# A change to a kernel

A Trainium2 kernel in raw Bass. Each change is traced through the code before it is run; then its result is given, and at the end why.

## The inputs

From the reference program:

~~~python
D_MODEL = 1024
BATCH = 1
SEQ = 512
DEPTH = 2
GRID_W = 64
CTX_LEN = 256
MIX_WIDTH = D_MODEL
NA_HEADS = 6
NA_HEAD_DIM = 64
NA_WIDTH = NA_HEADS * NA_HEAD_DIM
NA_WIN_H = 8
NA_WIN_W = 16
NA_QBLOCK = 16
NA_STRIP = NA_QBLOCK + NA_WIN_W
DIFF_HEADS = 4
DIFF_QK_DIM = 48
DIFF_V_DIM = 2 * DIFF_QK_DIM
DIFF_WIDTH = DIFF_HEADS * DIFF_V_DIM
DIFF_QBLOCK = 128
ROPE_BASE = 10000.0
CONV_WIDTH = MIX_WIDTH - NA_WIDTH - DIFF_WIDTH
CONV_TAPS = 31
COL_SPLITS = (NA_WIDTH, NA_WIDTH, DIFF_WIDTH, DIFF_WIDTH,
              NA_WIDTH, NA_WIDTH, DIFF_WIDTH, DIFF_WIDTH,
              CONV_WIDTH, CONV_WIDTH, CONV_WIDTH)
IN_COLS = 4 * NA_WIDTH + 4 * DIFF_WIDTH + 3 * CONV_WIDTH
EPS = 1e-6
NEG_INF = -1e30
CHUNK = 64
NORM_EPS = 1e-6
FFN_HALF = 0.5
D_FF = 2816
A_HEAD_DIM = 64
A_WIDTH = D_MODEL // 2
A_HEADS = A_WIDTH // A_HEAD_DIM
W_LORA = 64
A_LORA = 64
G_LORA = 128
GN_EPS = 64e-5
A_PROJ = 3 * A_WIDTH + W_LORA + A_LORA + G_LORA
B_WIDTH = D_MODEL // 2
B_BLOCKS = 8
def setup_inputs(seed=0):
    out = dict(first_inputs(seed))
    for name, value in second_inputs(seed + 1).items():
        if name != "x":
            out[name + "_2"] = value
    return out
def setup_inputs(seed=0):
    import zlib
    import numpy as np
    out = dict(_drawn_inputs(seed))
    spreads = {}
    factors = {'na_rpb': 8.0,
     'diff_lq1': 3.847,
     'diff_lk1': 3.18,
     'conv_b': 3.907,
     'conv_ln_b': 6.978,
     'l0_k_k_2': 34.151,
     'l0_k_a_2': 4.872,
     'l0_lnx_b_2': 5.23,
     'l0_gate_a_b_2': 8.0,
     'l0_gate_x_b_2': 8.0,
     'l0_ffn2_post_g_2': 3.397,
     'l1_ffn1_post_g_2': 3.596,
     'l1_ffn2_pre_g_2': 3.256,
     'l1_ffn2_post_g_2': 4.622,
     'l1_mix_post_g_2': 3.031}
    for name, (base, spread) in spreads.items():
        noise = np.random.default_rng([zlib.crc32(name.encode()), seed]).standard_normal(out[name].shape)
        drawn = base * np.exp(spread * noise) if base else spread * noise
        out[name] = __import__('jax').numpy.asarray(drawn.astype(out[name].dtype))
    for name, factor in factors.items():
        out[name] = (out[name] * factor).astype(out[name].dtype)
    return out
~~~

## The kernel

This version passes the check below. Parts that the changes do not touch are left out, as marked.

~~~python
import itertools
import math
from contextlib import ExitStack
import numpy as np
import concourse.bass as bass
from concourse import mybir
P = 128
D = 1024
DT = D // P
T = 512
TC = 256
TA = T + TC
# ... lines 13 to 16 left out
WIN_H, WIN_W = 8, 16
DF_HEADS, DF_QK = 4, 48
DF_V = 2 * DF_QK
# ... lines 20 to 29 left out
HD = 64
CH = 128
NCH = T // CH
LEVELS = [1, 2, 4, 8, 16, 32, 64]
SB_HEADS = 16
EPS = 1e-6
# ... lines 36 to 55 left out
    at, out = 0, {}
# ... lines 57 to 61 left out
CONSTS, N_CONST = {}, 0
# ... lines 63 to 111 left out
    def sig(self, name, *event, by=1):
        if name not in self.sems:
            self.sems[name] = self.new("s_" + name)
        self.count[name] = self.count.get(name, 0) + by
        self.latest = (self.sems[name], self.count[name])
        if event:
            self.value[event] = self.latest
        return self.sems[name], by
    def also(self, *event):
        self.value[event] = self.latest
    def at(self, *event):
        return self.value[event] if self.final else (None, 0)
    def last(self):
        return self.latest
# ... lines 126 to 128 left out
    def wait_ge(self, sem, value):
        if self.final and self.reached.get(id(sem), 0) < value:
            self.reached[id(sem)] = value
            self.e.wait_ge(sem, value)
class Mute:
    def then_inc(self, sem, by):
        return self
# ... lines 136 to 142 stand in the diff
    ALU = mybir.AluOpType
    ACT = mybir.ActivationFunctionType
    X_AXIS = mybir.AxisListType.X
    ADD, SUB, MUL, MAX = ALU.add, ALU.subtract, ALU.mult, ALU.max
    ctx = ExitStack()
    with ctx:
        def sb(name, shape, dtype=f32):
            return ctx.enter_context(nc.sbuf_tensor(name, shape, dtype))
        counts = Counts(lambda name: ctx.enter_context(nc.semaphore(name)))
        sig, also, at, last = counts.sig, counts.also, counts.at, counts.last
# ... lines 153 to 164 left out
        psum = ctx.enter_context(nc.psum_tensor("banks", [P, 4096], f32))
        banks = [psum[:, 512 * i:512 * i + 512] for i in range(8)]
        def C(name, rows=P):
# ... lines 168 to 173 left out
        class Area:
            made = 0
            def __init__(self, start=None):
                self.at = work_at if start is None else start
                self.end = (h_at + 4 * 2 * DT * TA) if start is not None and start < work_at else work_at + 4 * WORK
            def take(self, *shape, dtype=f32):
                Area.made += 1
                t = nc.alloc_sbuf_tensor_at(f"area{Area.made}", [P, *shape], dtype, offset=self.at)
                self.at += 4 * int(np.prod(shape))
                self.at += -self.at % 32
                assert self.at <= self.end, (self.at - self.end) / 4
                return t[tuple(slice(None) for _ in range(len(shape) + 1))]
# ... lines 186 to 195 left out
        mods, gs, gp, lam_cols = [], [], [], []
# ... lines 197 to 203 left out
        stat = small[:, 256:480]
# ... lines 205 to 208 left out
        def fence(q, e, who, where):
            e.drain().then_inc(*sig("fence_" + who, "fence", who, where))
# ... lines 211 to 231 left out
        def split_bufs(n):
            hi, lo = split_sb[slots[split_no[n]][0]]
# ... lines 234 to 252 left out
        def rest_of_weights(q, e, n, more=None, dve=False):
            while q.w <= ahead(n, more):
                m = q.w
                q.w += 1
                if order[m][2] and dve == ("ffn" in order[m][0]):
                    hi, lo = split_bufs(m)
# ... lines 259 to 265 left out
        def mm(e, out, lhsT, rhs, first, stop):
            return e.matmul(out, lhsT, rhs, start=first, stop=stop, skip_group_check=True)
# ... lines 268 to 271 left out
        def turned(e, out, in_):
            k = in_.shape[0]
            return e.transpose(out, in_, ident[0:k, 0:k])
        class Groups:
            made = turns = 0
        eps = const[:, CONSTS["eps"][0]:CONSTS["eps"][0] + 1]
        class Squares:
# ... lines 279 to 286 left out
            def square(self, q, e, s, j, src):
# ... lines 288 to 333 left out
            def root(self, q, e, s):
# ... lines 335 to 341 left out
        class Norm:
# ... lines 343 to 362 left out
            def act(self, q, e):
                for s in range(len(spans(self.total))):
                    for i, j, c0, c1 in self.each(s):
                        q.wait_ge(*at(self.tag, "full", i))
                        e.activation(h_hi[:, j, c0:c1], self.full[i % 3][:, 0:c1 - c0], ACT.Identity,
                                     bias=self.shift(j, s)).then_inc(*sig("h_hi", self.tag, "hi", i))
# ... lines 369 to 383 left out
            def lo(self, q, e, i):
                s, j = i // DT, i % DT
                c0, c1 = spans(self.total)[s]
                q.wait_ge(*at(self.tag, "hi", i))
                e.scalar_tensor_tensor(h_lo[:, j, c0:c1], self.full[i % 3][:, 0:c1 - c0], self.shift(j, s),
                                       h_hi[:, j, c0:c1].bitcast(f32), ADD, SUB).then_inc(
                    *sig("h_lo", self.tag, "lo", i))
            def pool(self, q, e, first, lead):
                if self.squares.on_pe:
                    return
                for s in range(len(spans(self.total))):
                    for j in range(1, DT - 1):
                        self.squares.added(q, e, s, j)
                    rest_of_weights(q, e, first, lead - 1)
# ... lines 398 to 422 left out
            def pool(self, q, e):
                for j in range(1, DT - 1):
                    self.squares.added(q, e, 0, j)
# ... lines 426 to 482 left out
            def pool(self, q, e, first, lead):
                rest_of_weights(q, e, first, lead - 1)
                if self.unscaled:
                    self.norm.pool(q, e)
                    rest_of_weights(q, e, first + lead + 1, 0)
# ... lines 488 to 631 left out
            def pool(self, q, e):
                for n in self.p.pieces:
                    rest_of_weights(q, e, n)
        class ProjectOut:
# ... lines 636 to 648 left out
            def steps(self, q, e):
                steps = list(self.lead)
# ... lines 651 to 705 left out
            def pool(self, q, e):
                for m in range(DT):
                    for n, _ in self.names[m]:
                        rest_of_weights(q, e, n)
                    if self.final and 1 < m:
                        for s in range(len(spans(self.total))):
                            self.squares.added(q, e, s, m - 1)
            def finished(self):
                return "projected", self.group(DT - 1, len(spans(self.total)) - 1)
        class Split:
            def __init__(self, tag, tiles):
                self.tag, self.tiles = tag, tiles
            def hi(self, q, e, i):
                hi, lo, src = self.tiles[i]
# ... lines 720 to 723 left out
            def lo(self, q, e, name, i):
                hi, lo, src = self.tiles[i]
                q.wait_ge(*at(self.tag, "z hi", i))
                e.tensor_tensor(lo, src, hi.bitcast(f32), SUB).then_inc(*sig(name, self.tag, "z lo", i))
# ... lines 728 to 730 left out
            def pool(self, q, e):
                for i in range(0, len(self.tiles), 2):
                    self.lo(q, e, "z_lo_pool", i)
# ... lines 734 to 816 left out
            def pool(self, q, e):
                for project, out in self.halves:
                    for n in project.pieces:
                        rest_of_weights(q, e, n)
                    out.pool(q, e)
# ... lines 822 to 934 left out
        class NaStage:
            KEYS = (0, GRID_W, 3 * GRID_W, 4 * GRID_W)
# ... lines 937 to 958 left out
            def st(self, k):
                return stat[:, 16 * (k % 4):16 * (k % 4) + 16]
# ... lines 961 to 984 left out
            def scores_pe(self, q, e, k):
# ... lines 986 to 988 left out
                for part in range(2):
                    for i in range(2):
                        h = slice(64 * i, 64 * i + 64)
                        if b < 4:
                            keys = (T, TA) if part else (self.KEYS[b], self.KEYS[b] + 256)
                            queries = slice(b * P, (b + 1) * P)
                        else:
                            keys, queries = (T, TA), slice(T + part * P, T + (part + 1) * P)
# ... lines 997 to 1057 left out
            def exp_act(self, q, e, k):
                p, b = self.steps[k]
                st = self.st(k)
                for i in range(2):
# ... lines 1062 to 1065 left out
                    for u in range(2):
# ... lines 1067 to 1069 left out
                        e.activation(s[:, c], src[:, c], ACT.Exp, bias=st[:, n:n + 1],
                                     accum_out=st[:, 8 + 2 * i + u:9 + 2 * i + u]).then_inc(
# ... lines 1072 to 1090 left out
            def max_dve(self, q, e, k):
                p, b = self.steps[k]
                st = self.st(k)
# ... lines 1094 to 1096 left out
                for i in range(2):
# ... lines 1098 to 1108 left out
                    else:
# ... lines 1110 to 1112 left out
                        e.tensor_scalar(st[:, 4 + 2 * i:6 + 2 * i], st[:, 2 * i:2 * i + 2], -1.0, None, MUL).then_inc(
                            *sig("softmax", self.tag, "max", k, i))
            def sums_dve(self, q, e, k):
                p, b = self.steps[k]
                st = self.st(k)
                q.wait_ge(*at(self.tag, "exp", k, 0))
                q.wait_ge(*at(self.tag, "exp", k, 1))
                if b < 4:
                    both = st[:, 8:12].rearrange("p (i u) -> p i u", i=2)
                    e.tensor_tensor(st[:, 0:2], both[:, :, 0], both[:, :, 1], ADD).then_inc(*sig("softmax"))
                    q.wait_ge(*last())
                    e.reciprocal(st[:, 12:14], st[:, 0:2]).then_inc(*sig("softmax"))
                else:
                    e.reciprocal(st[:, 12:16], st[:, 8:12]).then_inc(*sig("softmax"))
                also(self.tag, "one over", k)
            def diag_pool(self, q, e, k):
                p, b = self.steps[k]
                st = self.st(k)
# ... lines 1131 to 1133 left out
                for n in range(2 if b < 4 else 4):
                    at4 = 2 * n if b < 4 else n
                    e.tensor_scalar(self.diag[k % 3][:, at4, :], ident, st[:, 12 + n:13 + n], None, MUL).then_inc(
# ... lines 1137 to 1151 left out
            def fetch_bias(self, q, e, p):
                if p == 2:
                    q.wait_ge(*at(self.tag, "max", self.steps.index((0, 3)), 1))
                e.dma_start(self.bias[p % 2].rearrange("p i b n -> p (i b n)"), ins[f"rpb{self.l}"][p]).then_inc(
                    *sig(f"rpb{p % 2}", self.tag, "bias", p, by=16))
            def pool(self, q, e):
                for p in range(2):
                    q.wait_ge(*at(self.norm.tag, "lo", (len(spans(TA))) * DT - 1))
                    self.fetch_bias(q, e, p)
                for project in (self.k_of, self.v_of.p, self.g_of, self.q_of):
                    for n in project.pieces:
                        rest_of_weights(q, e, n)
                for k in range(self.n):
                    self.diag_pool(q, e, k)
                    if k == self.steps.index((0, 3)):
                        self.fetch_bias(q, e, 2)
        class LateStage:
            def __init__(self, l, total, place, mix, norm, mod):
# ... lines 1170 to 1181 left out
                self.k_of = Project(names(2), P, norm, TA)
                self.v_of = ToTokens(Project(names(3), P, norm, TA), self.v, self.raw)
                self.q_of = Project(names(6), P, norm, total)
                self.g_of = Project(names(7), DF_V, norm, total)
# ... lines 1186 to 1196 stand in the diff
                self.starts = {0: PAD, T: PAD + T + PAD}
                self.n_y = T if total == T else CONV_OUT
            def conv_parts(self):
                for i, project in enumerate(self.conv_of):
                    for m, s, c0, c1, u, bank in project.each():
                        yield project, 3 * i + m, m, s, c0, c1, u, bank
            def conv_act(self, q, e):
                k = 0
                for project, m, piece, s, c0, c1, u, bank in self.conv_parts():
# ... lines 1206 to 1213 left out
                    if m >= 4:
                        q.wait_ge(*at("projected", u))
                        e.activation(self.mix[:, 3 + m, c0:c1], bank, ACT.Silu).then_inc(
# ... lines 1217 to 1260 left out
            def rope_act(self, q, e, project, name, dst):
                which = {(m, s): i for i, m, s in self.rotated(project)}
                scale = DF_QK ** -0.5 if name == "q" else 1.0
                if name == "k":
                    q.wait_ge(*at(self.tag, "glu", 2 * len(spans(self.total)) - 1))
                else:
                    for t in self.v_of.all_turns()[-2:]:
                        q.wait_ge(*at("turned", t))
                for m, s, c0, c1, u, bank in project.each():
                    round_weights(q, e, project.pieces[m])
                    q.wait_ge(*at("projected", u))
                    if c0 >= T:
                        e.activation(dst[:, m, c0:c1], bank, ACT.Copy, scale=scale).then_inc(
                            *sig("evicted_act", "evicted", u))
                    else:
# ... lines 1276 to 1279 left out
                        e.activation(self.raw[i % 2], bank, ACT.Copy, scale=scale).then_inc(
# ... lines 1281 to 1291 left out
            def rope_pool(self, q, e, project, name, dst):
                for n in project.pieces:
                    rest_of_weights(q, e, n)
                    for i, m, s in self.rotated(project):
# ... lines 1296 to 1303 left out
                        e.tensor_tensor(d, d, self.tmp[i % 2], ADD).then_inc(
                            *sig("rope", self.tag, name, "rope", i))
            def keys(self, k):
                return TC if self.steps[k][1] >= 4 else TA
            def scores(self, k):
# ... lines 1309 to 1314 stand in the diff
                self.mod_pe(q, e, 1)
                self.rope_pe(q, e, self.k_of, "k")
                self.v_of.pe(q, e)
# ... lines 1318 to 1327 left out
                for s, *_ in self.ln_parts():
                    q.wait_ge(*at(self.tag, "ln root", s))
                q.wait_ge(*at(self.tag, "q", "sin", 3))
# ... lines 1331 to 1341 stand in the diff
                        self.scores_pe(q, e, k + 1)
                    drain(q, e, k - self.n)
            def mod_pe(self, q, e, n):
                if self.mod is not None:
                    self.mod.turn_pe(q, e, banks[7], n)
            def mod_dve(self, q, e, n):
                if self.mod is not None:
                    self.mod.third_dve(q, e, n)
            def scores_pe(self, q, e, k):
                h_, i = self.steps[k]
                c = slice(i * P, (i + 1) * P)
                s = self.scores(k)
                if k >= 2:
                    q.wait_ge(*at(self.tag, "exp", k - 2, 1))
                local = self.keys(k) == TA
                for parts in zip((512, 0, 256), (256, 512, 0)) if local else ((0, 0),):
                    for w, a in enumerate(parts):
                        if w and local and a == 0:
                            q.wait_ge(*at(self.tag, "s shared", k))
                        r, keys = slice(64 * w, 64 * w + 64), a - 256 if a else T
                        t = mm(e, s[:, w, a:a + 256], self.qd[r, h_, c], self.kd[r, h_, keys:keys + 256], True, True)
                        if w == 0 and a == 512:
                            t.then_inc(*sig("diff_shared", self.tag, "s shared", k))
                t.then_inc(*sig("diff_scores", self.tag, "s", k))
# ... lines 1366 to 1384 stand in the diff
                for half in range(n // 4 + 1):
                    q.wait_ge(*at(self.tag, "copied", k, half))
# ... lines 1387 to 1402 stand in the diff
                for i in (2, 3):
                    q.wait_ge(*at(self.tag, "k", "rot", i))
                    q.wait_ge(*at(self.tag, "k", "cos", i))
                self.v_of.act(q, e)
                self.rope_act(q, e, self.q_of, "q", self.qd)
                for g, (m, s, c0, c1, u, bank) in enumerate(self.g_of.each()):
                    round_weights(q, e, self.g_of.pieces[m])
                    q.wait_ge(*at("projected", u))
                    e.activation(self.mix[0:96, 3 + m, c0:c1], bank, ACT.Silu).then_inc(
                        *sig("evicted_act", "evicted", u))
# ... lines 1413 to 1453 stand in the diff
                    for m in range(2):
                        yy, uu = self.y[:, m, 0:self.n_y], self.u[:, m, k:k + self.n_y]
                        w = col(f"conv_w{self.l}", m * TAPS + k)
                        if k == 0:
                            e.tensor_scalar(yy, uu, w, col(f"conv_b{self.l}", m), MUL, ADD).then_inc(
                                *sig("taps", self.tag, "tap", m, 0))
                        else:
                            q.wait_ge(*at(self.tag, "tap", m, k - 1))
                            e.scalar_tensor_tensor(yy, uu, w, yy, MUL, ADD).then_inc(*sig("taps", self.tag, "tap", m, k))
                        yield
            def dve(self, q, e, drain):
# ... lines 1465 to 1469 left out
                for _ in range(self.taps_at[1]):
                    next(taps, None)
                some = lambda n: lambda i: [next(taps, None) for _ in range(n)]
# ... lines 1473 to 1476 left out
                for _ in taps:
                    pass
# ... lines 1479 to 1511 stand in the diff
                q.wait_ge(*at(self.tag, "s", k))
                e.reduce_max(st[:, 2:4], self.scores(k)[:, :, 0:self.keys(k)], X_AXIS, negate=True).then_inc(
                    *sig("softmax", self.tag, "max", k))
            def combine_dve(self, q, e, k):
# ... lines 1516 to 1528 stand in the diff
                self.rope_pool(q, e, self.k_of, "k", self.kd)
                self.v_of.pool(q, e)
# ... lines 1531 to 1536 stand in the diff
            def ln_squares(self, s, w):
                return [self.ln_sq[m][:, 0:w] if s == 0 else self.ln_sq[1][:, m * TC:m * TC + w] for m in range(2)]
            def ln_root(self, s, w):
                return self.ln_sq[s][:, 0:w]
            def ln_pe(self, q, e, g):
                for s, c0, c1, w, a in self.ln_parts():
                    if g == self.ln_at["mean"]:
# ... lines 1544 to 1549 left out
                        t.then_inc(*sig("ln_mm", self.tag, "ln mean", s))
                    if g == self.ln_at["sum"][s]:
                        q.wait_ge(*at(self.tag, "ln centred", s, 1))
                        for m in range(2):
                            q.wait_ge(*at(self.tag, "ln square", s, m))
                            mm(e, banks[4 + s][:, 0:w], ones, self.ln_squares(s, w)[m], m == 0, m == 1).then_inc(
                                *sig("ln_mm", self.tag, "ln sum", s, m))
            def ln_act(self, q, e, g):
                eps = const[:, CONSTS["eps"][0]:CONSTS["eps"][0] + 1]
                for s, c0, c1, w, a in self.ln_parts():
                    if g == self.ln_at["root"][s]:
# ... lines 1561 to 1564 left out
                        e.activation(rs, banks[4 + s][:, 0:w], ACT.Ln, scale=1.0 / CONV_W, bias=eps).then_inc(
                            *sig("ln_act"))
                        q.wait_ge(*last())
                        e.activation(rs, rs, ACT.Exp, scale=-0.5).then_inc(*sig("ln_act", self.tag, "ln root", s))
                    if g == self.ln_at["square"][s]:
                        for m in range(2):
# ... lines 1571 to 1573 left out
                            e.activation(self.ln_squares(s, w)[m], self.y[:, m, a:a + w], ACT.Square).then_inc(
# ... lines 1575 to 1577 left out
            def ln_silu(self, q, e):
                for s, c0, c1, w, a in self.ln_parts():
                    for m in range(2):
                        yy = self.y[:, m, a:a + w]
                        q.wait_ge(*at(self.tag, "ln scaled", s, m))
                        e.activation(yy, yy, ACT.Silu, bias=col(f"ln_b{self.l}", m)).then_inc(
                            *sig("ln_act", self.tag, "ln silu", s, m))
            def ln_dve(self, q, e):
                for s, c0, c1, w, a in self.ln_parts():
                    q.wait_ge(*at(self.tag, "ln mean", s))
                    for m in range(2):
                        yy = self.y[:, m, a:a + w]
                        e.scalar_tensor_tensor(yy, banks[4 + s][:, 0:w], -1.0 / CONV_W, yy, MUL, ADD).then_inc(
                            *sig("ln_dve", self.tag, "ln centred", s, m))
                for s, c0, c1, w, a in self.ln_parts():
                    q.wait_ge(*at(self.tag, "ln root", s))
# ... lines 1594 to 1605 left out
        class FirstLayer:
            LAST, EARLY = 6, (0, 1, 2, 3, 4, 5, 7, 8)
            def __init__(self, l, total, x_event, mod):
                self.l, self.total, self.mod, self.tag = l, total, mod, f"layer{l}"
                base = Area(mod_end)
                mix = base.take(9, TA)
                self.norm = Norm(self.tag, TA, lambda j, s: gs[l][:, j, s:s + 1], lambda j, s: mods[l][:, j, s:s + 1],
                                 x_event, Area(mod_end + 4 * 3 * TA), on_pe=l > 0)
                if l == 0:
                    first = Area(h_at)
                    here, there = [first.take(2 * D) for _ in range(6)], Area(base.at)
# ... lines 1617 to 1619 left out
                self.na = NaStage(l, total, Area(base.at), mix, self.norm, mod_l)
                self.late = LateStage(l, total, Area(base.at), mix, self.norm, mod_l)
                if l == 0:
# ... lines 1623 to 1635 stand in the diff
                                      z, total, y, self.add.squares, self.split.ready,
                                      lead=[(0, k) for k in self.EARLY] + [(1, k) for k in self.EARLY[:W_OUT_K[0]]])
                self.first, self.LEAD = self.na.k_of.pieces[0], 2
# ... lines 1639 to 1645 left out
            def begin_dve(self, q, e):
                self.mod.begin_dve(q, e)
                q.wait_ge(*at("scale", 0))
                self.norm.dve(q, e)
            def pe(self, q, e):
                if self.l:
                    self.norm.pe(q, e)
                self.na.pe(q, e)
                fence(q, e, "pe", self.tag + " na")
                steps = self.out.steps(q, e)
# ... lines 1656 to 1664 stand in the diff
                self.na.act(q, e)
                fence(q, e, "act", self.tag + " na")
                late, out_piece = self.late, self.out.names[0][0][0]
                def hi(i):
                    q.wait_ge(*at(late.tag, "ln gated"))
                    if 3 <= i < 7:
                        q.wait_ge(*at(late.tag, "fin", (i - 2) * (late.n // DF_HEADS) - 1))
                    self.split.hi(q, e, i)
                def drain(q, e, k):
                    if k >= -1:
                        for i in self.EARLY[2 * k + 2:2 * k + 4]:
                            hi(i)
                late.act(q, e, out_piece, drain)
                hi(self.LAST)
                self.out.act(q, e)
            def dve(self, q, e):
# ... lines 1681 to 1687 stand in the diff
                self.out.dve(q, e)
            def pool(self, q, e):
                if self.l:
# ... lines 1691 to 1698 stand in the diff
            def __init__(self, tag, w_name, z, parts, gain, lead):
                self.split = Split(tag, [(*part, tile) for part, tile in zip(parts, z)])
                self.add = AddNormed(tag, T, lambda j, s: col(gain, j), y_sb, Area(post_at))
                self.out = ProjectOut(tag, lambda m: [(w_name, m, 8)], parts, T, y_sb, self.add.squares, self.split.ready,
                                      lead=lead)
                self.first = piece_no[w_name, 0]
        class EvenMixer:
            RING = 6
            LEAD = 4
            NORM_AT = {1: "mean", 3: "var", 5: "gate"}
# ... lines 1709 to 1812 left out
            def bank_free(self, q, *key):
# ... lines 1814 to 1820 left out
                keys, i = list(of), of[key] - n
# ... lines 1822 to 1856 left out
            def pe(self, q, e):
# ... lines 1858 to 1875 left out
                steps, done = self.out.out.steps(q, e), NCH - 1
# ... lines 1877 to 2110 left out
            def early_act(self, q, e, i):
# ... lines 2112 to 2119 left out
                if i in (9, 10):
                    for p in (0, 1) if i == 9 else (2, 3):
                        q.wait_ge(*at(self.tag, "made", "w", p))
                        e.activation(self.wt[:, p, :, 1:CH + 1], self.by_chunk(self.bank("w", p)), ACT.Sigmoid,
                                     bias=col("w0", p)).then_inc(*sig("rwkv_left_act", self.tag, "left", "w", p))
# ... lines 2125 to 2136 left out
            def decay_act(self, q, e, p):
# ... lines 2138 to 2143 left out
                for c in range(NCH):
                    e.activation(dec[:, c, :], self.wt[:, p, c, :], ACT.Exp, scale=-self.RATE,
                                 bias=self.tot[:, p, 2 * NCH + c:2 * NCH + c + 1]).then_inc(
                        *sig("rwkv_step", self.tag, "decay", p))
            def inverse_act(self, q, e, p):
# ... lines 2149 to 2152 left out
                for c in range(NCH):
                    e.activation(inv[:, c, :], self.wt[:, p, c, 1:CH + 1], ACT.Exp, scale=self.RATE,
                                 bias=self.tot[:, p, 3 * NCH + c:3 * NCH + c + 1]).then_inc(
# ... lines 2156 to 2203 left out
            def root_act(self, q, e, c):
                gn_eps = const[:, CONSTS["eps"][0] + 1:CONSTS["eps"][0] + 2]
                e.preload_act_table_set("natural_log_exp_and_others")
                q.wait_ge(*at(self.tag, "made", "var", c))
                e.activation(self.sa, self.bank("var", c), ACT.Ln, scale=1.0 / HD, bias=gn_eps).then_inc(
                    *sig("rwkv_left_act", self.tag, "left", "var", c))
                q.wait_ge(*last())
                e.activation(self.sa, self.sa, ACT.Exp, scale=-0.5).then_inc(*sig("rwkv_step", self.tag, "y rstd", c))
# ... lines 2212 to 2377 left out
            def masked_dve(self, q, e, c, kind, half):
                upper = C("upper").rearrange("p (a b) -> p a b", a=2)
                two = slice(2 * half, 2 * half + 2)
# ... lines 2381 to 2441 left out
                e.scalar_tensor_tensor(self.y_of(c), self.in_pairs(self.bank("mean", c)), -1.0 / HD, self.y_of(c), MUL,
                                       ADD).then_inc(*sig("rwkv_dve", self.tag, "left", "mean", c))
# ... lines 2444 to 2771 left out
            def pool(self, q, e):
                for n in self.qk_of.pieces:
                    rest_of_weights(q, e, n)
                self.v_of.pool(q, e)
                rest_of_weights(q, e, self.out.first)
                for n in range(SB_HEADS + 1):
                    if n < SB_HEADS:
                        for g, js in self.PARTS:
                            for j in js:
                                q.wait_ge(*at(self.tag, "softplus", n, g))
                                self.before(e, self.block(self.sp_t[n % 2], j)[:, 0:P]).then_inc(
                                    *sig("sb_masked", self.tag, "sp", n, j))
                    if n >= 1:
                        h = n - 1
                        for g, js in ((2, (2,)), (1, (1, 3)), (0, (0,))):
                            for j in js:
                                q.wait_ge(*at(self.tag, "weights", h, g))
                                self.before(e, self.block(self.a_t[h % 2], j)[:, 0:P]).then_inc(
                                    *sig("sb_masked", self.tag, "w", h, j))
                self.out.out.pool(q, e)
# ... lines 2792 to 2881 left out
        at, n = CONSTS[name]
# ... lines 2883 to 2893 left out
    put("eps", np.tile(np.array([[EPS, GN_EPS]], f), (P, 1)))
# ... lines 2895 to 2921 left out
        at = np.clip(q - WIN_W // 2, 0, GRID_W - WIN_W)
        ok = (k >= at) & (k < at + WIN_W)
        rows = np.broadcast_to(kr[None, :] - r[:, None] + WIN_H - 1, ok.shape)
# ... lines 2925 to 2928 left out
    I = {k: np.asarray(v) for k, v in inp.items()}
# ... lines 2930 to 2933 left out
    def put(name, v, rows=P):
        at, n = COLUMNS[name]
# ... lines 2936 to 2951 left out
        for g, at in IN_PIECE.items():
# ... lines 2953 to 3005 left out
    at = 0
# ... lines 3007 to 3023 left out
~~~

## The check

Each version is built for the chip and then run in the instruction-level simulator with its race detector on. The run must end, and the outputs must be finite and agree with the reference within bounds. A version can fail by a data race, a semaphore race, a deadlock, NaN or inf, wrong values, a read of memory that it has not written, or a refusal by the build. The simulator fills memory that was never written with NaN and refuses most reads of bytes that still belong to an earlier tile.

## Change 1, to the kernel above

~~~diff
--- before.py
+++ after.py
@@ -136,7 +136,7 @@
     def matmul(self, *a, **k):
         return self
     transpose = activation = tensor_tensor = tensor_scalar = scalar_tensor_tensor = tensor_copy = matmul
-    memset = reciprocal = reduce_max = tensor_tensor_reduce = tensor_tensor_scan = affine_select = dma_start = drain = matmul
+    memset = reciprocal = reduce_max = reduce_sum = tensor_tensor_reduce = tensor_tensor_scan = affine_select = dma_start = drain = matmul
     preload_act_table_set = matmul
 def build(nc, ins, out_dram):
     f32, f32r = mybir.dt.float32, mybir.dt.float32r
@@ -1186,11 +1186,12 @@
                 place = Area(h_at)
                 self.p1, self.p2 = [place.take(TA) for _ in range(2)], [place.take(TA) for _ in range(2)]
                 self.pt = [place.take(TA) for _ in range(2)]
-                self.o_sb, self.o_sq = [place.take(DF_V) for _ in range(2)], place.take(DF_V)
+                two = total == TA
+                self.G, self.LAG = (3, 8) if two else (2, 7)
+                self.o_m, self.o_sq = [place.take(self.G, DF_V) for _ in range(2)], place.take(self.G, DF_V)
                 self.h_end = place.at
                 self.steps = [(h_, i) for h_ in range(DF_HEADS) for i in range(total // P)]
                 self.n = len(self.steps)
-                two = total == TA
                 self.taps_at = (10, 6, 4, 2, 4) if two else (10, 6, 4, 4, 2)
                 self.ln_at = {"mean": 1, "square": (1, 3), "sum": (2, 4), "root": (2, 4), "silu": 6} if two else {
                     "mean": 0, "square": (0,), "sum": (1,), "root": (1,), "silu": 2}
@@ -1309,6 +1310,22 @@
                 return psum[:, 1536 * (k % 2):1536 * (k % 2) + 1536].rearrange("p (w n) -> p w n", w=2)
             def st(self, k):
                 return stat[:, 16 * (k % 4):16 * (k % 4) + 16]
+            def gst(self, g, i):
+                a = 64 + 32 * (g % 4) + 4 * i
+                return stat[:, a:a + self.G]
+            def sum1(self, k):
+                a = 64 + 32 * (k // self.G % 4) + k % self.G
+                return stat[:, a:a + 1]
+            def o_at(self, k):
+                return self.o_m[k // self.G % 2][:, k % self.G, :]
+            def last_of(self, g):
+                return g * self.G + self.G - 1
+            def turned_back(self, j):
+                k = j - self.LAG
+                return k if 0 <= k < self.n else None
+            def closed(self, j, after):
+                g, rest = divmod(j - after, self.G)
+                return g if rest == self.G - 1 and 0 <= g < self.n // self.G else None
             def pe(self, q, e, drain):
                 for project in self.conv_of:
                     project.pe(q, e)
@@ -1331,11 +1348,11 @@
                 if self.mod is not None:
                     q.wait_ge(*at("mod third", 3))
                 self.scores_pe(q, e, 0)
-                for k in range(self.n + 4):
+                for k in range(self.n + self.LAG):
+                    if self.turned_back(k) is not None:
+                        self.back_pe(q, e, self.turned_back(k))
                     if 3 <= k < self.n + 3:
                         self.values_pe(q, e, k - 3)
-                    if k >= 4:
-                        self.back_pe(q, e, k - 4)
                     if 2 <= k < self.n + 2:
                         self.turn_pe(q, e, k - 2)
                     if k + 1 < self.n:
@@ -1366,19 +1383,17 @@
             def turn_pe(self, q, e, k):
                 p = self.p1[k % 2]
                 q.wait_ge(*at(self.tag, "p", k))
-                if k >= 2:
-                    q.wait_ge(*at(self.tag, "fin", k - 2))
+                if self.keys(k) == TA:
+                    if k:
+                        q.wait_ge(*at(self.tag, "copied", k - 1, self.keys(k - 1) // TA))
+                    for j in range(4):
+                        t = turned(e, banks[6][:, j * P:(j + 1) * P], p[:, (2 + j) * P:(3 + j) * P])
+                    t.then_inc(*sig("diff_turned", self.tag, "turned", k, 1))
                 if k:
                     q.wait_ge(*at(self.tag, "copied", k - 1, 0))
                 for j in range(2):
                     t = turned(e, banks[7][:, j * P:(j + 1) * P], p[:, j * P:(j + 1) * P])
                 t.then_inc(*sig("diff_turned", self.tag, "turned", k, 0))
-                if self.keys(k) == TA:
-                    if k:
-                        q.wait_ge(*at(self.tag, "o", k - 1))
-                    for j in range(4):
-                        t = turned(e, banks[6][:, j * P:(j + 1) * P], p[:, (2 + j) * P:(3 + j) * P])
-                    t.then_inc(*sig("diff_turned", self.tag, "turned", k, 1))
             def values_pe(self, q, e, k):
                 h_, i = self.steps[k]
                 n = self.keys(k) // P
@@ -1387,16 +1402,14 @@
                 if k:
                     q.wait_ge(*at(self.tag, "o", k - 1))
                 for j in range(n):
-                    t = mm(e, banks[6][:, 0:DF_V], self.pt[k % 2][:, j * P:(j + 1) * P],
+                    t = mm(e, banks[7][:, TC:TC + DF_V], self.pt[k % 2][:, j * P:(j + 1) * P],
                            self.v[:, 4 + j if j < 2 else j - 2, h_ * DF_V:(h_ + 1) * DF_V], j == 0, j == n - 1)
                 t.then_inc(*sig("diff_values", self.tag, "values", k))
             def back_pe(self, q, e, k):
-                q.wait_ge(*at(self.tag, "normed", k))
-                if k + 1 < self.n:
-                    q.wait_ge(*at(self.tag, "copied", k + 1, 0))
+                q.wait_ge(*at(self.tag, "normed", k // self.G))
                 if k:
                     q.wait_ge(*at(self.tag, "fin", k - 1))
-                turned(e, banks[7][0:DF_V, 0:P], self.o_sb[k % 2]).then_inc(*sig("diff_back", self.tag, "back", k))
+                turned(e, banks[7][0:DF_V, 3 * P:4 * P], self.o_at(k)).then_inc(*sig("diff_back", self.tag, "back", k))
             def act(self, q, e, out_piece, drain):
                 self.conv_act(q, e)
                 self.rope_act(q, e, self.k_of, "k", self.kd)
@@ -1413,41 +1426,45 @@
                     self.ln_act(q, e, g)
                 round_weights(q, e, out_piece)
                 e.preload_act_table_set("natural_log_exp_and_others")
-                for k in range(self.n + 3):
-                    if k >= 3:
-                        self.root_act(q, e, k - 3)
+                for k in range(self.n + 5):
+                    if self.closed(k, 5) is not None:
+                        self.root_act(q, e, self.closed(k, 5))
+                    if 3 <= k < self.n + 3:
+                        self.o_act(q, e, k - 3)
                     if 2 <= k < self.n + 2:
                         self.copy_act(q, e, k - 2)
                     if k < self.n:
                         self.exp_act(q, e, k)
                     drain(q, e, k - self.n)
-            def root_act(self, q, e, k):
-                st = self.st(k)
-                q.wait_ge(*at(self.tag, "o", k))
-                e.activation(self.o_sq, self.o_sb[k % 2], ACT.Square, accum_out=st[:, 9:10]).then_inc(*sig("diff_root"))
+            def o_act(self, q, e, k):
+                q.wait_ge(*at(self.tag, "values", k))
+                if k >= 2 * self.G:
+                    q.wait_ge(*at(self.tag, "back", k - 2 * self.G))
+                e.activation(self.o_at(k), banks[7][:, TC:TC + DF_V], ACT.Copy).then_inc(*sig("diff_o", self.tag, "o", k))
+            def root_act(self, q, e, g):
+                root = self.gst(g, 3)
+                q.wait_ge(*at(self.tag, "o mean", g))
+                e.activation(root, self.gst(g, 2), ACT.Ln, scale=1.0 / DF_V).then_inc(*sig("diff_root"))
                 q.wait_ge(*last())
-                e.activation(st[:, 10:11], st[:, 9:10], ACT.Ln, scale=1.0 / DF_V, bias=eps).then_inc(*sig("diff_root"))
-                q.wait_ge(*last())
-                e.activation(st[:, 11:12], st[:, 10:11], ACT.Exp, scale=-0.5).then_inc(
-                    *sig("diff_root", self.tag, "o root", k))
+                e.activation(root, root, ACT.Exp, scale=-0.5).then_inc(*sig("diff_root", self.tag, "o root", g))
             def copy_act(self, q, e, k):
                 if k >= 2:
                     q.wait_ge(*at(self.tag, "values", k - 2))
-                q.wait_ge(*at(self.tag, "turned", k, 0))
-                e.activation(self.pt[k % 2][:, 0:TC], banks[7][:, 0:TC], ACT.Copy).then_inc(
-                    *sig("diff_copied", self.tag, "copied", k, 0))
                 if self.keys(k) == TA:
                     q.wait_ge(*at(self.tag, "turned", k, 1))
                     e.activation(self.pt[k % 2][:, TC:TA], banks[6], ACT.Copy).then_inc(
                         *sig("diff_copied", self.tag, "copied", k, 1))
+                q.wait_ge(*at(self.tag, "turned", k, 0))
+                e.activation(self.pt[k % 2][:, 0:TC], banks[7][:, 0:TC], ACT.Copy).then_inc(
+                    *sig("diff_copied", self.tag, "copied", k, 0))
             def exp_act(self, q, e, k):
                 st, n = self.st(k), self.keys(k)
                 q.wait_ge(*at(self.tag, "max", k))
                 if k >= 2:
-                    q.wait_ge(*at(self.tag, "turned", k - 2, self.keys(k - 2) // TA))
+                    q.wait_ge(*at(self.tag, "turned", k - 2, 0))
                 for w, p in enumerate((self.p1[k % 2], self.p2[k % 2])):
                     e.activation(p[:, 0:n], self.scores(k)[:, w, 0:n], ACT.Exp, bias=st[:, 2 + w:3 + w],
-                                 accum_out=st[:, 4 + w:5 + w]).then_inc(
+                                 accum_out=st[:, 4:5] if w else self.sum1(k)).then_inc(
                         *sig("diff_exp", self.tag, "exp", k, w))
             def taps(self, q, e):
                 for k in range(TAPS):
@@ -1479,33 +1496,29 @@
                 self.ln_dve(q, e)
                 self.mod_dve(q, e, 3)
                 self.ln_gated(q, e)
-                for k in range(self.n + 4):
-                    if 3 <= k < self.n + 3:
-                        self.o_dve(q, e, k - 3)
-                    if k >= 4:
-                        self.fin_dve(q, e, k - 4)
+                for k in range(self.n + self.LAG):
                     if k < self.n:
                         self.max_dve(q, e, k)
                     if 1 <= k <= self.n:
                         self.combine_dve(q, e, k - 1)
-                    if 3 <= k < self.n + 3:
-                        self.norm_dve(q, e, k - 3)
+                    if self.turned_back(k) is not None:
+                        self.fin_dve(q, e, self.turned_back(k))
+                    if self.closed(k, 4) is not None:
+                        self.mean_dve(q, e, self.closed(k, 4))
                     drain(q, e, k - self.n)
-            def o_dve(self, q, e, k):
-                q.wait_ge(*at(self.tag, "values", k))
-                if k >= 2:
-                    q.wait_ge(*at(self.tag, "back", k - 2))
-                e.tensor_scalar(self.o_sb[k % 2], banks[6][:, 0:DF_V], self.st(k)[:, 6:7], None, MUL).then_inc(
-                    *sig("diff_o", self.tag, "o", k))
-            def norm_dve(self, q, e, k):
-                o = self.o_sb[k % 2]
-                q.wait_ge(*at(self.tag, "o root", k))
-                e.tensor_scalar(o, o, self.st(k)[:, 11:12], None, MUL).then_inc(*sig("diff_o", self.tag, "normed", k))
+            def mean_dve(self, q, e, g):
+                s1, total = self.gst(g, 0), self.gst(g, 2)
+                q.wait_ge(*at(self.tag, "exp", self.last_of(g), 1))
+                e.scalar_tensor_tensor(total, s1, DF_V * EPS, s1, MUL, MUL).then_inc(*sig("softmax"))
+                q.wait_ge(*at(self.tag, "o square", g))
+                e.reduce_sum(self.gst(g, 1), self.o_sq, X_AXIS).then_inc(*sig("softmax", self.tag, "o read", g))
+                q.wait_ge(*last())
+                e.tensor_tensor(total, total, self.gst(g, 1), ADD).then_inc(*sig("softmax", self.tag, "o mean", g))
             def fin_dve(self, q, e, k):
                 h_, i = self.steps[k]
                 m = self.mix[0:DF_V, 3 + h_, i * P:(i + 1) * P]
                 q.wait_ge(*at(self.tag, "back", k))
-                e.scalar_tensor_tensor(m, banks[7][0:DF_V, 0:P], lam_cols[self.l][0:DF_V, 0:1], m, MUL, MUL).then_inc(
+                e.scalar_tensor_tensor(m, banks[7][0:DF_V, 3 * P:4 * P], lam_cols[self.l][0:DF_V, 0:1], m, MUL, MUL).then_inc(
                     *sig("diff_fin", self.tag, "fin", k))
             def max_dve(self, q, e, k):
                 st = self.st(k)
@@ -1516,13 +1529,13 @@
                 st, n = self.st(k), self.keys(k)
                 p1, p2 = self.p1[k % 2][:, 0:n], self.p2[k % 2][:, 0:n]
                 q.wait_ge(*at(self.tag, "exp", k, 1))
-                e.reciprocal(st[:, 6:8], st[:, 4:6]).then_inc(*sig("softmax"))
+                e.reciprocal(st[:, 5:6], st[:, 4:5]).then_inc(*sig("softmax"))
                 q.wait_ge(*last())
-                e.scalar_tensor_tensor(st[:, 8:9], st[:, 4:5], lam_cols[self.l][:, 3:4], st[:, 7:8], MUL, MUL).then_inc(
+                e.scalar_tensor_tensor(st[:, 8:9], self.sum1(k), lam_cols[self.l][:, 3:4], st[:, 5:6], MUL, MUL).then_inc(
                     *sig("softmax"))
                 q.wait_ge(*last())
                 e.scalar_tensor_tensor(p1, p2, st[:, 8:9], p1, MUL, ADD).then_inc(*sig("softmax", self.tag, "p", k))
-            def pool(self, q, e, out_piece):
+            def pool(self, q, e, out_piece, drain):
                 for project in self.conv_of:
                     for n in project.pieces:
                         rest_of_weights(q, e, n)
@@ -1531,6 +1544,21 @@
                 self.rope_pool(q, e, self.q_of, "q", self.qd)
                 for n in self.g_of.pieces + [out_piece]:
                     rest_of_weights(q, e, n)
+                for g in range(self.n // self.G):
+                    self.squares_pool(q, e, g)
+                    drain(q, e, g - self.n // self.G)
+                    self.norm_pool(q, e, g)
+            def squares_pool(self, q, e, g):
+                o = self.o_m[g % 2]
+                q.wait_ge(*at(self.tag, "o", self.last_of(g)))
+                if g:
+                    q.wait_ge(*at(self.tag, "o read", g - 1))
+                e.tensor_tensor(self.o_sq, o, o, MUL).then_inc(*sig("diff_pool", self.tag, "o square", g))
+            def norm_pool(self, q, e, g):
+                o = self.o_m[g % 2]
+                root = self.gst(g, 3).rearrange("p (n a) -> p n a", a=1).broadcast_to((P, self.G, DF_V))
+                q.wait_ge(*at(self.tag, "o root", g))
+                e.tensor_tensor(o, o, root, MUL).then_inc(*sig("diff_pool", self.tag, "normed", g))
             def ln_parts(self):
                 for s, (c0, c1) in enumerate(spans(self.total)):
                     yield s, c0, c1, c1 - c0, 0 if c0 == 0 else T + PAD
@@ -1623,13 +1651,14 @@
                     mod.spread([self.na.k_of, self.na.v_of.p, self.na.g_of, self.na.q_of] + self.late.conv_of +
                                [self.late.k_of, self.late.v_of.p, self.late.q_of, self.late.g_of])
                 rows = [P] * 3 + [96] * 4 + [P] * 2
-                m_hi = Area(self.late.h_end).take(9, total, dtype=f32r)
+                m_hi = Area(self.late.h_end).take(8, total, dtype=f32r)
                 conv, y = Area(self.late.conv_at).take(8, total, dtype=f32r), Area(base.at).take(DT, total)
                 place = Area(self.late.v_at)
                 self.add = AddNormed(self.tag, total, lambda j, s: gp[l][:, j, s:s + 1], y, Area(h_at), place)
-                m_lo = [conv[:, i, :] for i in range(8)]
+                m_hi, m_lo = [m_hi[:, i, :] for i in range(8)], [conv[:, i, :] for i in range(8)]
+                m_hi.insert(self.LAST, place.take(total, dtype=f32r))
                 m_lo.insert(self.LAST, place.take(total, dtype=f32r))
-                z = [(m_hi[0:r, i, :], m_lo[i][0:r, :]) for i, r in enumerate(rows)]
+                z = [(m_hi[i][0:r, :], m_lo[i][0:r, :]) for i, r in enumerate(rows)]
                 self.split = Split(self.tag, [(*z[i], mix[0:r, i, 0:total]) for i, r in enumerate(rows)])
                 self.out = ProjectOut(self.tag, lambda m: [(f"w_out{l}", 2 * m, W_OUT_K[0]),
                                                            (f"w_out{l}", 2 * m + 1, W_OUT_K[1])],
@@ -1656,9 +1685,8 @@
                 def drain(q, e, k):
                     if k == 1:
                         q.wait_ge(*at(self.late.tag, "exp", self.late.n - 1, 1))
-                    if k in (1, 2):
-                        for _ in range(3):
-                            next(steps)
+                    for _ in range((0, 3, 3, 2, 2)[k] if 0 <= k < 5 else 0):
+                        next(steps)
                 self.late.pe(q, e, drain)
                 self.out.pe(q, e, steps)
             def act(self, q, e):
@@ -1681,7 +1709,7 @@
                 self.na.dve(q, e)
                 fence(q, e, "dve", self.tag + " na")
                 def drain(q, e, k):
-                    if k >= 0:
+                    if 0 <= k < 4:
                         self.split.lo(q, e, "z_lo_dve", self.EARLY[2 * k + 1])
                 self.late.dve(q, e, drain)
                 self.split.lo(q, e, "z_lo_dve", self.LAST)
@@ -1691,8 +1719,12 @@
                     q.wait_ge(*at(*self.norm.x_event(1, DT - 1)))
                 self.na.pool(q, e)
                 fence(q, e, "pool", self.tag + " na")
-                self.late.pool(q, e, self.out.names[0][0][0])
-                for i in self.EARLY[::2]:
+                early = list(self.EARLY[::2])
+                def drain(q, e, k):
+                    if k == -1:
+                        self.split.lo(q, e, "z_lo_pool", early.pop(0))
+                self.late.pool(q, e, self.out.names[0][0][0], drain)
+                for i in early:
                     self.split.lo(q, e, "z_lo_pool", i)
                 self.out.pool(q, e)
         class OutOfMixer:
~~~

### Trace

1. The hunks, in order.
 - `Mute` gains `reduce_sum`.
 - `LateStage` gets `G, LAG` = (3, 8) or (2, 7), `o_m` (2 tiles of `[G, 96]`) and `o_sq` as `[G, 96]`. `o_sb` goes.
 - New index helpers: `gst`, `sum1`, `o_at`, `last_of`, `turned_back`, `closed`.
 - The PE loop runs n+LAG trips, with back before values.
 - `turn_pe` fills bank 6 first, then bank 7 columns 0:256. The wait on `fin` goes.
 - `values_pe` moves from bank 6 to bank 7 columns 256:352. `back_pe` moves to bank 7 columns 384:512, and its wait on `copied` goes.
 - ACT: n+5 trips, `o_act` evicts, `root_act` works per group, the two copies swap, and exp number one accumulates into `sum1`.
 - DVE: `mean_dve` replaces `o_dve` and `norm_dve`. `fin` moves after combine, which now reads `sum1`.
 - Pool: `squares_pool`, a `drain`, then `norm_pool` per group.
 - `m_hi` keeps eight tiles, and tile `LAST` goes into `place`.
 - PE drain takes (0, 3, 3, 2, 2) steps, DVE drain is capped at 4, and Pool drain does one `lo` at k == -1.

2. Sizes. Layer 0 has total 768, so n = 4·6 = 24 and there are 8 groups of 3. With total 512, n = 16 and there are 8 groups of 2. Both divide evenly. Area at `h_at`: limit 4·2·8·768 = 49152 B. Six tiles of 768 words take 18432, `o_m` takes 2·1152 = 2304, `o_sq` 1152, and `m_hi` 8·3072 = 24576. The total is 46464, which fits; nine tiles would have reached 49536. `place` grows by 3072 B, and its neighbours are left out.

3. Does the statistics ring collide? `gst` reaches 64 + 96 + 12 + 3 = 175 of 224 columns, and `st` stays below 64. Group g+4 first writes `sum1` at exp 3g+12, after `max` of that step. DVE issues `mean_dve(g)` at trip 3g+6, ahead of that `max`, and both signal on `softmax`. The ring holds for G = 2 too (trip 2g+5 against 2g+8). `root` of g+4 follows `o_act` steps that wait on `back`, hence on the older `normed`. This closes.

4. New operands. `reduce_sum` of a `[P, 3, 96]` tile over X gives three columns. Pool reads and writes SBUF only. The scale in `norm_pool` is a broadcast view of `gst(g, 3)`, written by ACT before `o root`. `eps` is replaced by `DF_V * EPS * s1 * s1`, which after 1/DF_V is EPS·s1²; the unnormalised output has mean square s1² times the old one, so the algebra agrees. `scalar_tensor_tensor` there is (s1·c)·s1. The same-engine chain waits on `last()` or on a later increment of `softmax`. This closes.

5. Early trips for a cycle, G = 3. Values 2 runs at PE trip 5, o 2 at ACT trip 5, squares 0 on Pool, mean 0 at DVE trip 6, root 0 at ACT trip 7, normed 0, and back 0 at PE trip 8. `o_act(6)` at ACT trip 9 waits for back 0 from PE trip 8. With G = 2: mean 0 at 5, root 0 at 6, back 0 at 7. Middle trips repeat this shift, so there is no cycle.

6. Bank 7. At PE trip k, `values_pe(k-3)` signals and then `turn_pe(k-2)` writes columns 0:256, waiting only on `p` and `copied` of k-3. ACT may at that time read columns 256:352 in `o_act(k-3)`. Likewise `fin_dve(k-8)` reads 384:512 while `values_pe(k-3)` writes; nothing there waits for that `fin`. No bytes are shared, so an address-only comparison sees nothing. The Trainium skill's PSUM page says two engines on one bank and quadrant collide even at disjoint columns. This is a genuine hazard. Whether it is reported depends on how the detector treats disjoint columns of a bank.

7. Does interleaving spoil accumulation? The values matmuls form one unbroken group, with `j == 0` as start and no transpose between them. Nothing is lost.

8. The end of the loop, layer 0. ACT drains: at trip 23, `hi` 0 and 1; at trip 24, 2 and 3 (3 waits fin 5); at trip 25, 4 and 5 (5 waits fin 17); at trip 26, 7 and 8. Fin 17 is at DVE trip 25 and needs normed 5, root at ACT trip 22. DVE drains give `lo` 1, 3, 5, 8 at trips 24 to 27, each after its `hi`. These are in order.

9. Who makes `lo` of tiles 0, 2, 4 and 7? Pool, from `early = list(self.EARLY[::2])`. The first is made by `drain(q, e, g - self.n // self.G)` when it equals -1, so at g = 7. That call stands after `self.squares_pool(q, e, 7)`, whose first wait is `q.wait_ge(*at(self.tag, "o", self.last_of(g)))`, that is o 23. Tile 2 comes later still, after `norm_pool(7)`.

10. When can o 23 occur? `o_act(23)` at ACT trip 26 waits on `values` 23. `values_pe(k - 3)` issues it at PE trip 26.

11. What does PE do before trip 26? At the end of trip 25 it calls drain with 1, and `(0, 3, 3, 2, 2)[1]` = 3 calls of `next(steps)`. The lead list begins `(0, 0), (0, 1), (0, 2)`, and `self.split.ready` is passed for their waits. If a step consumes its tile's hi and lo, step one needs `z lo` 0, which Pool produces only after o 23. The cycle is: PE trip 25 waits for Pool's lo 0; Pool waits for ACT's o 23; ACT waits for values 23; values 23 sits behind PE's own wait. Before the change Pool ran its `lo` loop straight after the weights, so the same three steps could run.

12. Do the left-out lines break the cycle? The bodies of `ready` and `steps` are not printed. The old count of six steps in drains 1 and 2 matches tiles 0 to 5, which `hi` serves one per step. Only a step that ignores lo would escape. With n = 16 the same holds: drain 1 at trip 17, values 15 at trip 18, Pool waiting on o 15.

13. Later drains. At trip 26 values 23 already stands ahead of the drain, and mean 7 (DVE trip 27) and root 7 (ACT trip 28) need nothing from PE after it. ACT reaches trip 28 without PE, so drain 2 alone would be safe. The fault is drain 1 only.

14. Weighing. The cycle of step 11 would stop every schedule in the first layer that uses this stage, resting on `ready` covering lo. The bank 7 overlaps of step 6 come earlier in time, and would be named first only if disjoint columns of a bank are policed. The deadlock is the more likely first report, the bank conflict is second, and a pass needs both to fall away.

Verdict before the run: it deadlocks (chance of passing: 21 in 100).

### Result

The version failed with a data race.

~~~text
PsumBankConflict: PSUM bank conflict (core 0): Activation READ(banks) and the earlier PE WRITE(banks) both use PSUM bank 7, partitions 0-31, and nothing orders them: the earlier instruction is PE instruction #2144 and engine Activation is only synchronized with PE instructions through #2138.
Prior Instruction I-3744 :  PE Matmult out=[dt.float32@banks_set+3712:[[4096, 128], [1, 128]]] in=[dt.float32@const_set:[[2178, 128], [1, 128]], dt.float32@area47_96_set+128:[[768, 128], [1, 128]]] start_tensor_calc=True stop_tensor_calc=True is_transpose=True tile_size=(128, 128) tile_position=(0, 0)  update:S[s_diff_turned]++1
Current Instruction I-22914 : ACT Activation wait:S[s_diff_values]>=1 out=[dt.float32@area52_101_set:[[288, 128], [1, 96]]] in=[dt.float32@banks_set+3840:[[4096, 128], [1, 96]], 0, 1, 0] func=ActivationFunctionType.Copy  update:S[s_diff_o]++1
~~~

## Trying a fix

Step 6 found it: the ACT read at 3840, `o_act(0)`, meets PE #2144 at 3712, `turn_pe(1)`, in bank 7; PE is known only through #2138. The `values_pe`, `turn_pe` and `back_pe` writes each need the preceding reads finished. Step 11's likely Pool cycle is mended too.

~~~diff
--- before.py
+++ after.py
@@ -1392,4 +1392,5 @@
                 if k:
                     q.wait_ge(*at(self.tag, "copied", k - 1, 0))
+                    q.wait_ge(*at(self.tag, "o", k - 1))
                 for j in range(2):
                     t = turned(e, banks[7][:, j * P:(j + 1) * P], p[:, j * P:(j + 1) * P])
@@ -1402,4 +1403,7 @@
                 if k:
                     q.wait_ge(*at(self.tag, "o", k - 1))
+                back = self.turned_back(k + 3)
+                if back is not None:
+                    q.wait_ge(*at(self.tag, "fin", back))
                 for j in range(n):
                     t = mm(e, banks[7][:, TC:TC + DF_V], self.pt[k % 2][:, j * P:(j + 1) * P],
@@ -1408,4 +1412,6 @@
             def back_pe(self, q, e, k):
                 q.wait_ge(*at(self.tag, "normed", k // self.G))
+                q.wait_ge(*at(self.tag, "copied", min(k + self.LAG - 3, self.n - 1), 0))
+                q.wait_ge(*at(self.tag, "o", min(k + self.LAG - 4, self.n - 1)))
                 if k:
                     q.wait_ge(*at(self.tag, "fin", k - 1))
@@ -1722,5 +1728,5 @@
                 early = list(self.EARLY[::2])
                 def drain(q, e, k):
-                    if k == -1:
+                    for _ in range({-2: 2, -1: 1}.get(k, 0)):
                         self.split.lo(q, e, "z_lo_pool", early.pop(0))
                 self.late.pool(q, e, self.out.names[0][0][0], drain)
~~~

Bank 7 now passes in turn through `back`, `fin`, `values`, `o`, `turned` and `copied`, and every new wait names work of the same or an earlier trip. Pool makes tiles 0 and 2 after squares 6 and tile 4 after squares 7, before the norms that could close a cycle with PE. The left-out waits of the output steps, their bank choice and the neighbours of the enlarged `place` remain the main risks. Chance of passing: 69 in 100.

The patched version passed the check.

The run bears out that ordering bank 7 cures the conflict; nothing was run on a chip. The `o` wait in `back_pe` is already implied until PE stops transposing. The overlap of `turn_pe` with `o_act`, of `values_pe` with `fin_dve`, and of `back_pe` with `copy_act`, is given up. The Pool hunk rests on left-out waits of the output steps and was not tested alone, so it is not proven needed.

## Why change 1 failed

The rule is in the Trainium skill's PSUM page: two engines on one bank and quadrant collide even at disjoint columns. Before the change the values product stood in bank 6, whose transposes waited on `"o", k - 1`; in bank 7, `turn_pe` waited on `fin` and `back_pe` on `copied`. On a chip, an overlap in time raises `PSUM_COLLISION` and can corrupt the read.

The trace in hindsight. Step 6 named the pair, then left it open: "Whether it is reported depends on how the detector treats disjoint columns of a bank." The skill's rule is per bank and quadrant, and the result counts the conflict as a data race. Step 14 therefore ranked a certain unordered pair at trip 3 below a stall at trip 25.

Step 13 is false. In the failing version the `lo` of tiles 2 and 4 follows `norm_pool(7)`, which needs `mean_dve(7)` at DVE trip 27. In that trip `fin_dve(19)` comes first and waits for `back` 19, issued in PE trip 27, behind drain 2. So drain 2 would block too if its steps need those tiles.

The deadlock of step 11 was never reached in a run and stays likely. In the patched version `lo` 0 and 2 come before `squares_pool(7)` and its wait on `o` 23, and `lo` 4 comes before `norm_pool(7)`. That frees drains 1 and 2 if the left-out steps take the tiles in the order of `EARLY` and each waits only for its own tile; those waits are not printed.

To carry over. When a change moves a matmul result into spare columns of a PSUM bank that other work uses, check that every PE write and every access by another engine that touch the same bank and quadrant are ordered, one way or the other, disjoint columns included.
